# A change to a kernel

A Trainium2 kernel in raw Bass. Each change is traced through the code before it is run; then its result is given, and at the end why.

## The inputs

From the reference program:

~~~python
D_MODEL = 1024
BATCH = 1
SEQ = 256
DEPTH = 2
EPS = 1e-6
D_FF = 2816
CONV_WIDTH = 4
D_RG = D_MODEL // 2
RG_BLOCKS = 8
RG_C = 8.0
ML_HEADS = 4
D_ML = D_MODEL // 2
ML_HEAD_DIM = D_ML // ML_HEADS
ML_CHUNK = 128
D_AB_IN = 2 * D_RG + 4 * D_ML + 2 * ML_HEADS
NSA_HEADS = 16
NSA_GROUPS = 4
NSA_HEAD_DIM = 64
NSA_KV = NSA_GROUPS * NSA_HEAD_DIM
NSA_WIDTH = NSA_HEADS * NSA_HEAD_DIM
CMP_BLOCK = 32
CMP_STRIDE = 16
CMP_HIDDEN = 256
SEL_BLOCK = 64
SEL_TOPN = 8
WINDOW = 256
NSA_QBLOCK = 64
NSA_BRANCHES = 3
D_NSA_IN = NSA_WIDTH + 6 * NSA_KV + NSA_BRANCHES * NSA_HEADS
FORCED_SCORE = 1e6
N_EVEN = (DEPTH + 1) // 2
N_ODD = DEPTH // 2
DEPTH_2 = 1
CTX_LEN = 256
GRID_W = 64
POOL_WINDOWS = (2, 4, 8, 16)
POOL_WIDTH = D_MODEL // 2
POOL_GROUP = POOL_WIDTH // len(POOL_WINDOWS)
RET_HEADS = 4
RET_DK = 128
RET_DV = 256
RET_CHUNK = 128
ROPE_BASE = 10000.0
QK_WIDTH = RET_HEADS * RET_DK
V_WIDTH = RET_HEADS * RET_DV
OFF_POOL = 0
OFF_Q = OFF_POOL + POOL_WIDTH
def setup_inputs(seed=0):
    out = dict(first_inputs(seed))
    for name, value in second_inputs(seed + 1).items():
        if name != "x":
            out[name + "_2"] = value
    return out
def setup_inputs(seed=0):
    import zlib
    import numpy as np
    out = dict(_drawn_inputs(seed))
    spreads = {}
    factors = {'rg_b_r': 27.541,
     'rg_b_i': 8.0,
     'ml_conv_b': 5.144,
     'ml_b_i': 64.0,
     'nsa_pe_k': 8.0,
     'nsa_k_b1': 39.263,
     'nsa_v_b1': 7.943,
     'nsa_b_gate': 4.309,
     'norm_mix_g_2': 7.103,
     'norm_ffn_g_2': 36.376,
     'pool_scale_2': 3.134,
     'ret_norm_g_2': 24.036,
     'final_g_2': 7.757}
    for name, (base, spread) in spreads.items():
        noise = np.random.default_rng([zlib.crc32(name.encode()), seed]).standard_normal(out[name].shape)
        drawn = base * np.exp(spread * noise) if base else spread * noise
        out[name] = __import__('jax').numpy.asarray(drawn.astype(out[name].dtype))
    for name, factor in factors.items():
        out[name] = (out[name] * factor).astype(out[name].dtype)
    return out
~~~

## The kernel

This version passes the check below. Parts that the changes do not touch are left out, as marked.

~~~python
import concourse.bass as bass
from concourse import mybir
import numpy as np
from contextlib import ExitStack
F32 = mybir.dt.float32
F32R = mybir.dt.float32r
F16 = mybir.dt.float16
U32 = mybir.dt.uint32
ALU = mybir.AluOpType
ACT = mybir.ActivationFunctionType
AX = mybir.AxisListType
P = 128
T = 256
TT = T // P
D = 1024
KD = D // P
# ... lines 17 to 21 left out
RAW, SPLIT = 6, 3
# ... lines 23 to 49 left out
WHOLE = {*(G_QUERY - i for i in range(1, 5)), *(G_NSA + n for n in (5, 6, 7, 8)),
# ... lines 51 to 53 left out
        self.sem, self.base = sem, 0
    def at(self, n):
        return self.sem, n + self.base
# ... lines 57 to 63 left out
class Arena:
    def __init__(self, nc, tag, start, end):
        self.nc, self.tag, self.at, self.end = nc, tag, start, end
    def __call__(self, name, cols, parts=P, dt=F32):
        size = (cols * (2 if dt == F16 else 4) + 31) // 32 * 32
        t = self.nc.alloc_sbuf_tensor_at(f"{self.tag}_{name}", [parts, cols], dt, offset=self.at)
        self.at += size
        assert self.at <= self.end, (self.tag, name, self.at, self.end)
        return t[:, :]
def sbuf_plan(nc):
    base = (nc.sbuf_base + 31) // 32 * 32
    end = nc.sbuf_usable_end // 32 * 32
    ring_end = base + (RAW + 2 * SPLIT) * TILE * 4
    keep = end - (3 * 8192 + 4256)
    return base, ring_end, keep, end
class Modulation:
    def __init__(self, kernel):
        self.k = kernel
        self.at = kernel.ring_end + 80384
# ... lines 83 to 88 left out
        self.rows, self.spill = work("rows", 2 * D), work("spill", D)
# ... lines 90 to 98 left out
    def place(self, n):
# ... lines 100 to 102 left out
    def load_rows(self, sp, part):
        rows = self.cond_rows(part)
        if COLUMNS[part][0]:
            sp.wait_ge(*self.summed.at(self.sums(COLUMNS[part][0])))
        sp.dma_start(rows, self.k.dram["cond_rows"][:, 0:rows.shape[1]].partition_broadcast(P).rearrange("p a d -> p (a d)")
                     ).then_inc(self.rows_here.sem, 16)
    def make_rows(self, act, part):
        at = list(COLUMNS).index(part) + 1
        act.wait_ge(*self.rows_here.at(16 * at))
        self.k.nc.scalar.activation(self.cond_rows(part), self.cond_rows(part), ACT.Silu).then_inc(self.rows_made.sem, 1)
    def load_column(self, sp, n):
# ... lines 114 to 117 left out
        sp.dma_start(self.place(n), self.k.dram["ada_cols"][n]).then_inc(self.here[n % SLOTS].sem, 16)
    def column(self, dve, n, part):
        rows = self.cond_rows(part)
        if n == COLUMNS[part][0]:
            dve.wait_ge(*self.rows_made.at(list(COLUMNS).index(part) + 1))
# ... lines 123 to 127 left out
    def keep(self, act, at):
# ... lines 129 to 152 left out
class Context:
# ... lines 154 to 158 left out
        self.rows = work("in", TT * D).rearrange("p (t d) -> p t d", t=TT)
# ... lines 160 to 162 left out
        work.at = kernel.ring_end + 80 * 1024
# ... lines 164 to 181 left out
    def scalar_rows(self, act):
# ... lines 183 to 188 left out
        s_.activation(self.ss, self.ss, ACT.Sqrt, scale=1.0 / D, bias=self.k.eps).then_inc(self.var.sem, 1)
# ... lines 190 to 192 left out
        v_, k = self.k.nc.vector, self.k
# ... lines 194 to 198 left out
        for n, (part, s, g) in enumerate(((1, 0, 6), (1, 1, 6), (4, 0, 7))):
# ... lines 200 to 221 left out
    def vector_columns(self, dve):
        v_, g = self.k.nc.vector, self.k
# ... lines 224 to 228 left out
        def lows(b):
            dve.wait_ge(*self.high.at(2 * b + 2))
            for k in (2 * b, 2 * b + 1):
                v_.tensor_tensor(self.hcT[1][:, k, :], self.turned_part(k), self.hcT[0][:, k, :].bitcast(F32), ALU.subtract
                                 ).then_inc(self.low.sem, 1)
# ... lines 234 to 239 left out
class Kernel:
    def __init__(self, nc, dram, out):
        self.nc, self.dram, self.out = nc, dram, out
        self.ctx = ExitStack()
        self.base, self.ring_end, self.keep, self.end = sbuf_plan(nc)
        rings = Arena(nc, "ring", self.base, self.ring_end)
        self.raw = rings("raw", RAW * TILE)
        self.high = rings("high", SPLIT * TILE, dt=F32R)
        self.low = rings("low", SPLIT * TILE, dt=F32R)
        keep = Arena(nc, "keep", self.keep, self.end)
        self.x = keep("x", KD * T).rearrange("p (k t) -> p k t", k=KD)
        self.xw = Arena(nc, "alias", keep.at, keep.at + 8192)("xT", KD * T).rearrange("p (k t) -> p k t", k=KD)
        self.spare_at = keep.at + 8192
        self.xT = tuple(keep(f"xT{n}", KD * T, dt=F32R).rearrange("p (k t) -> p k t", k=KD) for n in ("high", "low"))
# ... lines 254 to 264 left out
        self.banks = self.ctx.enter_context(nc.psum_tensor("bank", [P, 8 * 512], F32))
# ... lines 266 to 269 left out
        self.retired, self.blocks, self.update, self.closing = [], ExitStack(), None, None
# ... lines 271 to 314 left out
        at = (n - N_TILES + 4) % RAW * TILE
        return self.raw[:, at:at + TILE]
    def parts(self, n):
        at = (self.highs(n) - (N_TILES - len(WHOLE)) + 1) % SPLIT * TILE
# ... lines 319 to 353 left out
        cut = slice(0, self.width(n))
        self.nc.scalar.activation(self.parts(n)[0][:, cut], self.raw_slot(n)[:, cut], ACT.Copy).then_inc(self.high_done.sem, 1)
    def make_lows(self, pool, used_end):
        end = min(used_end + SPLIT, self.first + self.tiles)
        def low(n, loop=0):
# ... lines 359 to 383 left out
    def loads(self, sp, used_end, end=None):
        end = end or min([used_end + SPLIT + RAW, self.first + self.tiles] + [w + RAW for w in WHOLE if w >= used_end])
# ... lines 386 to 418 left out
        v_ = self.nc.vector
# ... lines 420 to 584 left out
    def ffn(self, g0, gain, part, beside=None, skip=0, early=None):
        nc, ps = self.nc, self.psum
        v_, s_ = nc.vector, nc.scalar
# ... lines 588 to 600 left out
        N = FFN_GROUPS
# ... lines 602 to 635 left out
        def _(pe):
            def gate_up(i, second, loop):
# ... lines 638 to 641 left out
                high, low = self.parts(n)
# ... lines 643 to 659 left out
            def down(i, loop, start, stop):
                n = tile_d(i)
                self.need(pe, n, 3 * loop)
                high, low = self.parts(n)
                pe.wait_ge(*hlow.at(loop + (i + 1)))
                for j in range(KD):
                    for f in range(2):
                        at = slice(f * D + j * P, f * D + (j + 1) * P)
                        last = self.product(ps[4 + j // 2][:, (j % 2) * T:(j % 2 + 1) * T], (high[:, at], low[:, at]),
# ... lines 669 to 694 left out
            if beside:
                pe.wait_ge(*hlow.at(N))
                beside.tensor(pe)
            down(N - 1, 0, False, True)
        @self.block.scalar
        def _(act):
            if first:
# ... lines 702 to 706 left out
                for k in range(KD):
# ... lines 708 to 710 left out
                    s_.activation(self.xT[0][:, k, :], self.x[:, k, :], ACT.Copy, scale=gain[:, k:k + 1]).then_inc(self.xhigh.sem, 1)
# ... lines 712 to 745 left out
            mod.make_rows(act, part)
# ... lines 747 to 749 left out
            if beside:
                beside.scalar_rows(act)
            step(N - 1)
            if beside:
                beside.scalar_columns(act)
        @self.block.vector
        def _(dve):
            if first:
                link = Chain(dve, self.dve_chain)
                def weights(i, k):
                    high, low = self.parts(g0 + i)
# ... lines 761 to 765 left out
                    v_.tensor_tensor(low[:, at], self.raw_slot(g0 + i)[:, at], high[:, at].bitcast(F32), ALU.subtract
                                     ).then_inc((self.first_low if k < 3 else self.low_done).sem, 1)
                for k in range(KD):
                    weights(k // 4, k % 4)
                    dve.wait_ge(*self.xhigh.at(k + 1))
                    v_.scalar_tensor_tensor(self.xT[1][:, k, :], self.x[:, k, :], gain[:, k:k + 1],
                                            self.xT[0][:, k, :].bitcast(F32), ALU.mult, ALU.subtract).then_inc(self.xlow.sem, 1)
# ... lines 773 to 789 left out
            def step(i, loop=0):
# ... lines 791 to 798 left out
                v_.tensor_tensor(h[1], pair(i, 1), h[0].bitcast(F32), ALU.subtract).then_inc(hlow.sem, 1)
# ... lines 800 to 803 left out
            for n in columns(1):
                mod.column(dve, n, part)
            for turn in range(TURNS):
                for i in (2, 3):
                    step(i, turn * 2)
                    for n in columns(i + 2 * turn):
                        mod.column(dve, n, part)
                    if first:
                        self.prepare_vector_later(dve, i + 2 * turn)
            if beside:
                beside.vector_rows(dve)
            step(N - 1)
            if beside:
                beside.vector_columns(dve)
# ... lines 818 to 826 left out
        self.update, self.closing = ("half", 4, None), tile_d(N - 1)
# ... lines 828 to 874 left out
    def rows_product(self, pe, g0, tile, actT, kn, banks, done):
        for k in range(kn):
            w = self.ring_tile(pe, g0, tile + k // 2)
            for t in range(TT):
                for half in range(2):
                    at = (k % 2) * D + half * 512
# ... lines 881 to 888 left out
    def ab_constants(self):
        work = Arena(self.nc, "abc", self.ring_end + 20 * 1024, self.keep)
# ... lines 891 to 897 left out
        self.wif_parts = tuple(work(f"wif{n}", 36 * KD, dt=F32R).rearrange("p (k f) -> p k f", f=36) for n in ("high", "low"))
# ... lines 899 to 912 left out
    def prepare_vector(self, dve):
        v_, link = self.nc.vector, Chain(dve, self.dve_chain)
# ... lines 915 to 919 left out
        v_.scalar_tensor_tensor(y, s1, -1.0, mx, ALU.mult, ALU.subtract).then_inc(self.lam1.sem, 1)
        dve.wait_ge(*self.wsplit.at(1))
        v_.tensor_tensor(self.wif_parts[1], self.wif, self.wif_parts[0].bitcast(F32), ALU.subtract).then_inc(self.wsplit.sem, 1)
    def prepare_vector_later(self, dve, group):
        v_, link = self.nc.vector, Chain(dve, self.dve_chain)
# ... lines 925 to 936 left out
    def ab(self):
        nc, ps, G = self.nc, self.psum, G_AB
        v_, s_ = nc.vector, nc.scalar
# ... lines 940 to 945 left out
        xs = work("xs", TT * D).rearrange("p (t d) -> p t d", t=TT)
# ... lines 947 to 949 left out
        work.at = self.constants_end
# ... lines 951 to 966 left out
        def over(name, at, n, parts=P, dt=F32):
            return Arena(nc, f"abo_{name}", at, self.keep)(name, n, parts=parts, dt=dt)
# ... lines 969 to 972 left out
        yA = tuple(over(f"y{n}", qk_at + 64 + 4096 * i, 4 * T, dt=F32R).rearrange("p (c t) -> p c t", c=4)
                   for i, n in enumerate(("high", "low")))
        yB = self.xT
# ... lines 976 to 980 left out
        done, freed, tapped, conv, z, ifs, rows, silus, gelu = self.counters(
            "ab_done", "ab_freed", "ab_tapped", "ab_conv", "ab_padded", "ab_if", "ab_rows", "ab_silu", "ab_gelu")
# ... lines 983 to 1004 left out
        def _(pool):
            g_ = nc.gpsimd
            pool.wait_ge(*mod.summed.at(mod.sums(COLUMNS["1A"][-1] + 1)))
            g_.memset(xa[:, :, 0:3], 0.0).then_inc(z.sem, 1)
            g_.memset(qk[:, :, 0:3], 0.0).then_inc(z.sem, 1)
            g_.memset(v1[:, :, :, 128:129], 1.0).then_inc(z.sem, 1)
            g_.memset(ones, 1.0).then_inc(z.sem, 1)
            self.make_lows(pool, G + AB_RG + 1 - SPLIT)
            pool.wait_ge(*xch.at(1))
            g_.tensor_tensor(xc_parts[1], xc, xc_parts[0].bitcast(F32), ALU.subtract).then_inc(xcl.sem, 1)
            self.make_lows(pool, G + 17)
        @self.block.tensor
        def _(pe):
            def unit(n):
# ... lines 1019 to 1021 left out
                self.stationary_cols(bank(n)[:, 0:T], w, n % 2, self.xT, pe if n == 0 else None,
# ... lines 1023 to 1025 left out
            def rows_half(n, half, between={}):
# ... lines 1027 to 1029 left out
                for k in range(4 * half, 4 * half + 4):
# ... lines 1031 to 1033 left out
                    for t in range(TT):
                        last = self.mm(bank(n + t)[:, :], self.cut(self.xT, slice(None), k, slice(t * P, (t + 1) * P)),
# ... lines 1036 to 1049 left out
            def out_tile(i):
                w = self.ring_tile(pe, G, AB_OUT[i])
                for j in range(KD):
                    for kk in range(2):
                        at = kk * D + j * P
# ... lines 1055 to 1066 left out
            for k in range(KD):
                last = self.mm(ps[5][0:36, 0:T], self.cut(wif_parts, slice(None), k), self.cut(self.xT, slice(None), k),
# ... lines 1069 to 1252 left out
        def _(dve):
# ... lines 1254 to 1288 left out
            v_.scalar_tensor_tensor(ex, mnP, 2.0, fr, ALU.mult, ALU.subtract).then_inc(r1.sem, 1)
# ... lines 1290 to 1294 left out
            link(v_.tensor_tensor_scan(cumP, mnP, ex, 0.0, ALU.add, ALU.subtract))
            v_.tensor_tensor(al, ir, cumP, ALU.subtract)
            link(v_.tensor_tensor(mnP, ir, cumP, ALU.subtract))
# ... lines 1298 to 1300 left out
            v_.tensor_tensor(mn, cumP, ex, ALU.subtract).then_inc(r4.sem, 1)
# ... lines 1302 to 1350 left out
            v_.tensor_tensor(yA[1], r, yA[0].bitcast(F32), ALU.subtract).then_inc(ydone.sem, 1)
# ... lines 1352 to 1361 left out
            for c in range(4):
                dve.wait_ge(*yhigh.at(2 * (c // 2) + 2))
                v_.scalar_tensor_tensor(yB[1][:, 4 + c, :], ps[c // 2][:, (c % 2) * T:(c % 2 + 1) * T],
                                        cols[:, 3, c:c + 1], yB[0][:, 4 + c, :].bitcast(F32), ALU.mult, ALU.subtract
# ... lines 1366 to 1368 left out
        self.update, self.closing = ("one", 4, None), G + AB_OUT[3]
    def nsa_constants(self):
        work = Arena(self.nc, "nsac", self.ring_end + 20 * 1024, self.keep)
# ... lines 1372 to 1385 left out
    def nsa(self):
        nc, ps, G = self.nc, self.psum, G_NSA
        v_, s_ = nc.vector, nc.scalar
# ... lines 1389 to 1395 left out
        work.at = self.nsa_small_end
# ... lines 1397 to 1416 left out
        gw_parts = tuple(work(f"gw{n}", 384, dt=F32R).rearrange("p (k n) -> p k n", k=KD) for n in ("high", "low"))
# ... lines 1418 to 1433 left out
        before = lambda n: max([m for m in range(n) if BANK[m] == BANK[n]], default=-1)
# ... lines 1435 to 1440 left out
        def _(pool):
            g_ = nc.gpsimd
            pool.wait_ge(*self.added.at(KD))
            self.clear_retired()
            g_.memset(causal[:, P:T], 0.0).then_inc(z.sem, 1)
            for i in range(2):
                g_.memset(XP[i][1][:, 64, :], 0.0).then_inc(z.sem, 1)
                g_.memset(hid[i].rearrange("p c g n -> p (c g n)"), 0.0).then_inc(z.sem, 1)
            g_.memset(kbd.rearrange("p a b n -> p (a b n)"), 0.0).then_inc(z.sem, 1)
            self.make_lows(pool, G + 2)
            pool.wait_ge(*small.at(16 * 9))
            for i in range(2):
                pool.wait_ge(*fd.at(2 * i + 2))
                for m in range(2):
                    at = pe_[:, 16 * i + 8 * m:16 * i + 8 * m + 8].unsqueeze(1).to_broadcast([P, 64, 8])
                    g_.tensor_tensor(XP[i][m][:, 0:64, :], X[i].rearrange("p g (n j) -> p (g n) j", j=8), at, ALU.add
                                     ).then_inc(positions.sem, 1)
            self.make_lows(pool, G + 12)
            for n in range(NS):
                pool.wait_ge(*scoef.at(n + 1))
                for b, t, cut in ((0, 0, slice(0, P)), (0, 1, slice(P, 384)), (1, 0, slice(0, P))):
                    w = SB[n % 4][:, b, cut]
                    last = g_.tensor_scalar(w, w, coef[n % 4][:, 2 * t + b:2 * t + b + 1], 1.0, ALU.mult, ALU.mult)
# ... lines 1464 to 1466 left out
        def _(pe):
            def project(n):
# ... lines 1469 to 1471 left out
                self.stationary_cols(bank(n)[:, 0:T], w, n % 2, self.xT, pe if n == 0 else None,
# ... lines 1473 to 1498 left out
            for k in range(KD):
                last = self.mm(ps[4][0:48, 0:T], self.cut(gw_parts, slice(None), k), self.cut(self.xT, slice(None), k),
# ... lines 1501 to 1569 left out
            self.moving_cols(pe, [ps[1 + t][:, :] for t in range(TT)], G, 12, self.xT, vdone,
# ... lines 1571 to 1620 left out
            self.cols_product(pe, G, 14, self.xT, KD, 4, olow)
        @self.block.scalar
        def _(act):
# ... lines 1624 to 1632 left out
            g2 = gates.rearrange("p t h b -> p (t h b)")
# ... lines 1634 to 1659 left out
            s_.activation(g2, g2, ACT.Sigmoid).then_inc(gated.sem, 1)
# ... lines 1661 to 1684 left out
            def o_high(j):
                act.wait_ge(*spv.at(4 * j + 4))
                for k in (2 * j, 2 * j + 1):
                    s_.activation(self.xT[0][:, k, :], ps[j][:, (k % 2) * T:(k % 2 + 1) * T], ACT.Copy).then_inc(ohigh.sem, 1)
# ... lines 1689 to 1705 left out
        def _(dve):
# ... lines 1707 to 1709 left out
            v_.tensor_tensor(gw_parts[1], gw, gw_parts[0].bitcast(F32), ALU.subtract).then_inc(gsplit.sem, 1)
# ... lines 1711 to 1755 left out
            v_.tensor_tensor(flat, flat, mx.unsqueeze(2).to_broadcast([P, 32, 16]), ALU.subtract).then_inc(mxs.sem, 1)
# ... lines 1757 to 1786 left out
            def o_low(j):
                dve.wait_ge(*ohigh.at(2 * j + 2))
                for k in (2 * j, 2 * j + 1):
                    v_.tensor_tensor(self.xT[1][:, k, :], ps[j][:, (k % 2) * T:(k % 2 + 1) * T],
                                     self.xT[0][:, k, :].bitcast(F32), ALU.subtract).then_inc(olow.sem, 1)
# ... lines 1792 to 1814 left out
        self.update, self.closing = ("one", 4, None), G + 17
# ... lines 1816 to 1820 left out
        v_ = self.nc.vector
# ... lines 1822 to 1830 left out
        v_ = self.nc.vector
# ... lines 1832 to 1837 left out
    def gate_row(self, part, banks):
        for k in range(KD):
            last = self.nc.tensor.matmul(self.psum[banks[k // 4]][:, (k % 4) * P:(k % 4 + 1) * P],
                                         self.modT[:, 8 * part + k, 0:1].to_broadcast([P, P]), self.ident,
                                         start=True, stop=True)
        return last
    def second(self):
        nc, ps, G = self.nc, self.psum, G_SECOND
        v_, s_ = nc.vector, nc.scalar
# ... lines 1847 to 1849 left out
        def at(name, kb, cols, dt=F32):
            return Arena(nc, f"mix2_{name}", self.ring_end + 1024 * kb - 64 * (kb >= 16), self.keep)(name, cols, dt=dt)
# ... lines 1852 to 1875 left out
        S = at("S", 72, 2048).rearrange("p (s h e) -> p s h e", s=2, h=4)
# ... lines 1877 to 1885 left out
        both, shaped, lgy, lge, lgr = self.counters("s2_root_both", "s2_shaped", "s2_lgy", "s2_lge", "s2_lg")
# ... lines 1887 to 1893 left out
        def _(sp):
            self.loads(sp, G + 3, end=G + 12)
# ... lines 1896 to 1907 left out
        def _(pe):
            def unit(n):
                v, b, who = units[n]
                if n == 0:
                    pe.wait_ge(*c.low.at(4))
                if n >= 2:
                    pe.wait_ge(*freed.at(2 * n - 2))
                self.moving_cols(pe, [ps[(2 * n + t) % 4][:, :] for t in range(TT)], G, 2 * v, hcT if who == "c" else self.xT,
                                 done, n + 1 == NU or units[n + 1][0] != v, {0: c.low, FIRST_X: self.xlow}.get(n),
# ... lines 1917 to 1921 left out
            def column(n):
# ... lines 1923 to 1928 left out
                self.stationary_cols(ps[n % 4][:, 0:T], w, n % 2, self.xT, None,
# ... lines 1930 to 2030 left out
        def _(act):
# ... lines 2032 to 2065 left out
            s_.activation(R2, R2, ACT.Sqrt, scale=1.0 / D, bias=self.eps).then_inc(self.var.sem, 1)
# ... lines 2067 to 2069 left out
            for k in range(KD):
                act.wait_ge(*shaped.at(k + 1))
                s_.activation(self.xT[0][:, k, :], sq[:, k, :], ACT.Identity, bias=self.modT[:, k, 0:1]).then_inc(self.xhigh.sem, 1)
# ... lines 2073 to 2092 left out
            self.modulation.keep(act, at)
# ... lines 2094 to 2167 left out
        def _(dve):
# ... lines 2169 to 2181 left out
            def low(k):
                dve.wait_ge(*self.xhigh.at(k + 1))
                v_.scalar_tensor_tensor(self.xT[1][:, k, :], sq[:, k, :], self.modT[:, k, 0:1], self.xT[0][:, k, :].bitcast(F32),
                                        ALU.add, ALU.subtract).then_inc(self.xlow.sem, 1)
            for k in range(KD):
                v_.scalar_tensor_tensor(sq[:, k, :], self.x[:, k, :], self.gA[:, 3, k:k + 1], R2, ALU.mult, ALU.mult
                                        ).then_inc(shaped.sem, 1)
                if k:
                    low(k - 1)
            low(KD - 1)
# ... lines 2192 to 2194 left out
            v_.scalar_tensor_tensor(y, s1, -1.0, mx, ALU.mult, ALU.subtract).then_inc(lgy.sem, 1)
# ... lines 2196 to 2207 left out
            for t in range(TT):
# ... lines 2209 to 2214 left out
                v_.tensor_tensor(lo, ra, rb, ALU.subtract)
# ... lines 2216 to 2255 left out
            for t in range(TT):
                for h in range(4):
                    n = 4 * t + h
                    last = v_.tensor_scalar(yv[:, t, h, :], yv[:, t, h, :], mv[:, n, 0:1], mv[:, n, 1:2], ALU.subtract, ALU.mult)
            last.then_inc(yn.sem, 1)
            for g in range(4):
                dve.wait_ge(*phigh.at(2 * (g // 2) + 2))
                v_.scalar_tensor_tensor(mT[1][:, g, :], ps[6 + g // 2][:, (g % 2) * T:(g % 2 + 1) * T], pscale[:, g:g + 1],
                                        mT[0][:, g, :].bitcast(F32), ALU.mult, ALU.subtract).then_inc(plow.sem, 1)
            dve.wait_ge(*gfree.at(8))
            def retained_low(b):
                dve.wait_ge(*rhigh.at(2 * b + 2))
                for k in (2 * b, 2 * b + 1):
                    v_.tensor_tensor(rT[1][:, k, :], ps[4 + b][:, (k % 2) * T:(k % 2 + 1) * T], rT[0][:, k, :].bitcast(F32),
                                     ALU.subtract).then_inc(rlow.sem, 1)
# ... lines 2271 to 2283 left out
            def merged_low(b):
                dve.wait_ge(*mhigh.at(b + 1))
                v_.tensor_tensor(two(mgT[1], b), ps[b][:, :], two(mgT[0], b).bitcast(F32), ALU.subtract).then_inc(mlow.sem, 2)
# ... lines 2287 to 2301 left out
        self.update, self.closing = ("gate", 4, self.modT[:, 16:24, 0]), G + OUT + 3
    def peer(self):
        nc, ps, G, mod = self.nc, self.psum, G_PEER, self.modulation
        v_, s_, g_ = nc.vector, nc.scalar, nc.gpsimd
        self.begin_stage()
        N = PEER_KEYS
        N0, EXP_AT, TURN_AT, GATE_AT = 39, 32, 36, 104
        DENSE, PICKED, CHUNK = 192, 64, 8
        QUADS = DENSE // 4
        PICKS = PEER_HEADS * PEER_TOPK // 2
        a_at = self.keep - N * T * 4 + 2048
        side = Arena(nc, "peerS", self.base, self.base + 4 * TILE * 4)
        high = side("high", 2 * D, dt=F32R).rearrange("p (s n) -> p s n", s=2)
        low = side("low", 2 * D, dt=F32R).rearrange("p (s n) -> p s n", s=2)
        g2 = Arena(nc, "peerG2", side.at, a_at)("g2", D)
        units_at = side.at
        O1 = side("O1", 16 * P)
        third = Arena(nc, "peerS3", side.at, a_at)
        third = [third(n, D, dt=F32R) for n in ("high", "low")]
        side.at += 16 * P * 4
        side = Arena(nc, "peerS2", side.at, a_at)
        xraw = side("raw", 3 * D).rearrange("p (s n) -> p s n", s=3)
# ... lines 2324 to 2329 left out
        MAIN_HIGH, PACKED, MAIN_LOW = slice(0, P), slice(P, 2 * P), slice(2 * P, 3 * P)
        after = Arena(nc, "peerA", a_at, self.keep)
        A = after("A", N * DENSE).rearrange("p (n t) -> p n t", t=DENSE)
        rows = [after(f"row{i}", D) for i in range(4)]
        raw_more = [after(f"raw{i}", D) for i in range(2)]
        after.at = self.ring_end + 32 * 1024 + 46 * 1024 + 64
        apart = after("apart", 2 * CHUNK * PICKED).rearrange("p (b n t) -> p b n t", b=2, n=CHUNK)
        row_of, place_of = (after(name, PICKS, dt=U32) for name in ("row_of", "place_of"))
        acts, share = after("acts", PICKS), after("share", PICKS)
# ... lines 2339 to 2346 stand in the diff
            place = (m - (0 if m < 96 else 96 if m < N + 13 else N + 13)) % deep
            raw_before.append(max((k for k in range(m) if raw_place[k] == place), default=None))
            raw_count.append(raw_place.count(place) + 1)
            raw_place.append(place)
        def raw_of(m):
            if m >= 2 * N - 2:
                return last_raw[:, m % 2, :]
            s = raw_place[m]
            return xraw[:, s, :] if s < 3 else raw_more[s - 3]
        def halves_of(m, part):
            if m == 2 * N - 1:
# ... lines 2358 to 2364 stand in the diff
        keys = at("keys", 0, TILE)
        mod.rows = [at(f"row{i}", 8 + 2 * i, 512) for i in range(2)]
        small = at("small", 12, 32)
        jot_, bias = small[:, 0:16], small[:, 16:24]
        xs = at("xs", 16, KD * T).rearrange("p (k t) -> p k t", k=KD)
        qT = at("qT", 16, 16 * T).rearrange("p (c t) -> p c t", c=16)
        rank = Arena(nc, "peerR", self.ring_end + 32 * 1024, self.ring_end + 32 * 1024 + 46 * 1024 + 64)
        sc = rank("sc", 32 * P).rearrange("p (r n) -> p r n", r=32)
        spare = rank("spare", 8 * P).rearrange("p (r n) -> p r n", r=8)
# ... lines 2374 to 2389 left out
        (last_high,) = self.counters("ex_last_high")
# ... lines 2391 to 2397 left out
        SHARED, FIRST_PICK, LAST_PICK, HELP_AT = N + 2, 11, 122, 98
# ... lines 2399 to 2404 left out
        def left_on_dve(m):
            n = m - SHARED
            if m < SHARED:
                return m >= HELP_AT and m % 2 == 0
            return n < FIRST_PICK or n < LAST_PICK and (n - FIRST_PICK) % 7 in (2, 4, 6)
        def low_made(m, h):
            if h and m >= SHARED:
                return low_right.at(m - SHARED + 1)
            mine = sum(left_on_dve(i) for i in range(m + 1))
            if not h and left_on_dve(m):
                return low_left.at(mine)
            return made_low.at((2 * m + h + 1 if m < SHARED else SHARED + m + 1) - mine)
        counted, shared, row_used, moved_up, folded = self.counters("pk_counted", "pk_shared", "pk_row_used", "pk_moved", "pk_folded")
# ... lines 2418 to 2420 left out
        picked_sum = self.banks[:, 2 * 512:4 * 512]
# ... lines 2422 to 2432 left out
        xturned, xcopied, banked, weighed, tailed, meaned, root2, inverted, finaled, ended_act, ended_dve, last_low = self.counters(
# ... lines 2434 to 2436 left out
        x_rows = self.x.rearrange("p k t -> p (k t)").rearrange("p (t d) -> p t d", t=TT)
# ... lines 2438 to 2441 left out
        final, spill = O1[:, D:2 * D], rows[2]
        units = Arena(nc, "peerU", units_at, units_at + 4 * TILE * 2)
        uhigh, ulow, ucol = (units(n, 16 * P, dt=F16).rearrange("p (q n) -> p q n", q=16) for n in ("high", "low", "col"))
# ... lines 2445 to 2452 left out
        def _(sp):
# ... lines 2454 to 2459 left out
            for m in range(2 * N):
                if m in (2 * N - 24, 2 * N - 18):
                    last = 2 * N - 2 if m == 2 * N - 24 else 2 * N - 1
                    sp.wait_ge(*gal.at(12))
                    sp.dma_start(raw_of(last), experts[last % N, :, D:]).then_inc(loaded[6 + last % 2].sem, 16)
# ... lines 2465 to 2470 left out
                if before is not None:
                    for h in range(2):
                        sp.wait_ge(*low_made(before, h))
                half = slice(0, D) if m < N else slice(D, 2 * D)
                sp.dma_start(raw_of(m), experts[m % N, :, half]).then_inc(loaded[raw_place[m]].sem, 16)
# ... lines 2476 to 2483 left out
                    sp.wait_ge(*gc.at(2))
                    sp.dma_start(final, self.dram["final_g"].partition_broadcast(P).rearrange("p a d -> p (a d)")
                                 ).then_inc(here_final.sem, 16)
            for i, t in enumerate(ORDER):
                for h in (1, 0):
                    sp.wait_ge(*(ended_act, ended_dve)[h].at(i + 1))
                    sp.dma_start(self.out[0, t * P:(t + 1) * P, h * 512:(h + 1) * 512], xt[:, t, h, :]).then_inc(stored.sem, 16)
            sp.wait_ge(*stored.at(64))
# ... lines 2492 to 2497 stand in the diff
                        pool.wait_ge(*made_high.at(2 * m + h + 1))
                        if picks_at(m - SHARED):
                            pool.wait_ge(*low_made(m - 1, 1))
                        g_.tensor_tensor(halves_of(m, 1)[:, cut], raw_of(m)[:, cut], halves_of(m, 0)[:, cut].bitcast(F32),
                                         ALU.subtract).then_inc(made_low.sem, 1)
                if m == 8:
                    g_.iota(token[:, 0:1].bitcast(U32), [[1, 1]], base=0, channel_multiplier=1).then_inc(counted.sem, 1)
                if m < N - 8:
# ... lines 2506 to 2510 left out
                        pool.wait_ge(*aside_here[b].at(16 * N // CHUNK // 2))
                for i in places_at(m - N if m < N + 4 else max(m - SHARED, 4)):
                    if i >= 16 and i % 8 == 0:
                        pool.wait_ge(*shared.at(i // 8))
                    g_.indirect_dma_start(acts[:, i:i + 1], None, aside.rearrange("p n (t o) -> (p n t) o", o=1),
                                          bass.IndirectOffsetOnAxis(place_of[:, i:i + 1], 0)).then_inc(acts_here[i // 8 % 2].sem, 16)
                for i in rows_at(m - N if m < N else max(m - SHARED, 0)):
                    if i >= 4:
# ... lines 2519 to 2524 stand in the diff
                pool.wait_ge(*weighted_up.at(h + 1))
                g_.tensor_tensor(x_rows[0:PICKED, 1, half], x_rows[0:PICKED, 1, half], rows[3][0:PICKED, half], ALU.add
                                 ).then_inc(added_up.sem, 1)
            pool.wait_ge(*here_final.at(16))
            for i, t in enumerate(ORDER):
                pool.wait_ge(*tailed.at(2 * i + 1))
                g_.tensor_tensor(xt[:, t, 0, :], xt[:, t, 0, :], final[:, 0:512], ALU.mult).then_inc(finaled.sem, 1)
        @self.block.tensor
        def _(pe):
# ... lines 2534 to 2543 left out
            def up(n, halves=range(2)):
# ... lines 2545 to 2548 left out
                for h in halves:
                    pe.wait_ge(*low_made(n, h))
                    for k in range(4 * h, 4 * h + 4):
                        last = self.product(ps[n % 2][:, 0:T], [u[:, n % 2, k * P:(k + 1) * P] for u in (high, low)],
                                            [x[:, k, :] for x in self.xT], k == 0, k == KD - 1)
# ... lines 2554 to 2566 left out
            def down(n):
                m = N + n
                pe.wait_ge(*gal.at(n // 2 + 1))
                for h in range(2):
                    pe.wait_ge(*low_made(m, h))
                    main(n, h, n == 0, False)
                    packed(n, h, n == 0, False).then_inc(used.sem, 1)
            def main(n, h, start, stop):
                return self.product(ps[4 + h][:, :], [cell(n)[:, part] for part in (MAIN_HIGH, MAIN_LOW)],
                                    [halves_of(N + n, i)[:, h * 512:(h + 1) * 512] for i in range(2)], start, stop)
            def packed(n, h, start, stop):
                for i in range(2):
                    last = nc.tensor.matmul(ps[6 + h][:, :], cell(n)[:, PACKED], halves_of(N + n, i)[:, h * 512:(h + 1) * 512],
# ... lines 2580 to 2589 left out
            for k in range(KD):
                pe.wait_ge(*xlow.at(k + 1))
                for n in range(2):
                    last = self.mm(ps[n][:, 0:T], self.cut(w, slice(None), slice(k * 256 + n * P, k * 256 + (n + 1) * P)),
                                   self.cut(self.xT, slice(None), k), k == 0, k == KD - 1)
# ... lines 2595 to 2599 left out
            for n in range(2, 16):
                if n >= 4:
                    pe.wait_ge(*freed.at(n - 3))
                self.stationary_cols(ps[n % 4][:, 0:T], self.ring_tile(pe, G_QUERY, n // 2), n % 2, self.xT).then_inc(done.sem, 1)
# ... lines 2604 to 2652 left out
            for h in range(2):
                for n in (N - 3, N - 2, N - 1):
                    if h == 0:
                        pe.wait_ge(*gal.at(n // 2 + 1))
                    pe.wait_ge(*(last_low.at(h + 1) if n == N - 1 else low_made(N + n, h)))
# ... lines 2658 to 2664 left out
        def _(act):
# ... lines 2666 to 2671 left out
            def split(m, h):
# ... lines 2673 to 2680 left out
                s_.activation(halves_of(m, 0)[:, cut], raw_of(m)[:, cut], ACT.Copy).then_inc(made_high.sem, 1)
            def split_last():
                m = 2 * N - 1
                act.wait_ge(*tile_here(m))
                for h in range(2):
                    cut = slice(h * 512, (h + 1) * 512)
                    s_.activation(halves_of(m, 0)[:, cut], raw_of(m)[:, cut], ACT.Copy).then_inc(last_high.sem, 1)
# ... lines 2688 to 2710 left out
            def split_weighted(p):
                n = 2 * p + 1
                if p >= 2:
                    act.wait_ge(*used.at(2 * N + 2 * (n - 4) + 2))
                if weighted(n):
                    act.wait_ge(*upmult.at(n - N0 - 1))
                s_.activation(cells(p)[:, :, 0:DENSE], A[:, n - 1:n + 1, :], ACT.Copy)
                if p in (2, 3):
                    act.wait_ge(*upmult.at(N - N0 - 2))
                elif p >= 4:
                    act.wait_ge(*gal.at(p - 1))
                s_.activation(raw_cells(p), A[:, n - 1:n + 1, :], ACT.Copy).then_inc(gah.sem, 1)
# ... lines 2723 to 2728 left out
            for k in range(KD):
                act.wait_ge(*scaled.at(k + 1))
                s_.activation(self.xT[0][:, k, :], xs[:, k, :], ACT.Identity, bias=self.modT[:, 24 + k, 0:1]).then_inc(xhigh.sem, 1)
# ... lines 2732 to 2753 left out
            for n in range(N):
# ... lines 2755 to 2770 left out
                if n == GATE_AT:
                    act.wait_ge(*gr.at(1))
                    for b in range(2):
                        s_.activation(g2[:, b * 512:(b + 1) * 512], ps[2 + b][:, :], ACT.Copy).then_inc(gc.sem, 1)
                if n == N - 3:
                    act.wait_ge(*wmult.at(QUADS))
                    split_weighted(0)
                    split_weighted(1)
                split(n + 3, 0)
            split(N + 2, 1)
            for m in (N + 3, N + 4):
                for h in range(2):
# ... lines 2783 to 2790 stand in the diff
                    act.wait_ge(*row_used.at(PICKS))
                    s_.activation(rows[0][PICKED:, :], picked_sum[0:PICKED, :], ACT.Copy).then_inc(moved_up.sem, 1)
                if n == N - 12:
                    split_last()
                if n == N - 8:
                    s_.activation(self.stat[:, 23:24], self.eps, ACT.Sqrt)
            def square(i):
                t, cut = PIECES[i]
                act.wait_ge(*(added_up.at(i + 1) if t else weighed.at(i - 1)))
                s_.activation(spill[:, cut], x_rows[:, t, cut], ACT.Square, scale=1.0 / 32,
# ... lines 2801 to 2807 left out
            for h in range(2):
                act.wait_ge(*banked.at(h + 1))
                s_.activation(rows[1][0:PICKED, h * 512:(h + 1) * 512], ps[6 + h][PICKED:, :], ACT.Copy).then_inc(moved_up.sem, 1)
# ... lines 2811 to 2824 left out
        def _(dve):
# ... lines 2826 to 2842 left out
            def index_picked():
                dve.wait_ge(*tk3.at(1))
                dve.wait_ge(*counted.at(1))
                upper, lower = slice(0, PICKED), slice(PICKED, P)
                i1_, i2_, weight_ = (a[lower, 8:16].rearrange("p r k -> p (r k)") for a in (i1, i2, weight))
                row_, place_ = (eq.rearrange("p r k j -> p (r k j)")[lower, j * P:(j + 1) * P] for j in range(2))
                v_.tensor_scalar(token[:, 1:2], token[:, 0:1].bitcast(U32), 1.0, -float(PICKED), ALU.mult, ALU.add)
# ... lines 2850 to 2852 left out
                link(v_.tensor_scalar(place_, place_, float(PICKED), token[lower, 1:2], ALU.mult, ALU.add))
# ... lines 2854 to 2885 left out
            def x_low(k):
                dve.wait_ge(*xhigh.at(k + 1))
                v_.scalar_tensor_tensor(self.xT[1][:, k, :], xs[:, k, :], self.modT[:, 24 + k, 0:1],
                                        self.xT[0][:, k, :].bitcast(F32), ALU.add, ALU.subtract).then_inc(xlow.sem, 1)
# ... lines 2890 to 2902 left out
            for b in range(4):
# ... lines 2904 to 2910 left out
                if b == 3:
                    for t in range(TT):
                        sums = best.rearrange("p (b t h) k -> p t b h k", b=4, t=TT)[:, t]
                        v_.tensor_tensor(weight[:, 8 * t:8 * t + 8].rearrange("p (b h) k -> p b h k", b=4), sums,
                                         sums[:, :, :, 0:1].to_broadcast([P, 4, 2, 16]), ALU.subtract).then_inc(tk1.sem, 1)
# ... lines 2916 to 2924 left out
                for part, (which, out) in enumerate(((hi, i1), (lo, i2))):
                    link(v_.tensor_tensor(eq, which[:, r].unsqueeze(3).to_broadcast([P, 4, 16, 16]), jot_there if b else jot,
                                          ALU.is_equal))
                    link(v_.tensor_tensor(eq, eq, ids[:, r, part, :].unsqueeze(2).to_broadcast([P, 4, 16, 16]), ALU.mult))
# ... lines 2929 to 2941 left out
            v_.tensor_tensor(GL, GT, GH, ALU.subtract).then_inc(wpart.sem, 1)
# ... lines 2943 to 2947 left out
            def split_low(p):
                dve.wait_ge(*gah.at(p + 1))
                for place, tokens in ((slice(DENSE, 2 * P), slice(P, DENSE)), (MAIN_LOW, MAIN_HIGH)):
                    last = v_.tensor_tensor(cells(p)[:, :, place], raw_cells(p)[:, :, tokens], cells(p)[:, :, tokens].bitcast(F32),
                                            ALU.subtract)
                last.then_inc(gal.sem, 1)
            def low_half_of(m, h):
                cut = slice(h * 512, (h + 1) * 512)
                dve.wait_ge(*made_high.at(2 * m + h + 1))
                v_.tensor_tensor(halves_of(m, 1)[:, cut], raw_of(m)[:, cut], halves_of(m, 0)[:, cut].bitcast(F32), ALU.subtract
                                 ).then_inc((low_left, low_right)[h].sem, 1)
            for n in range(N0, N):
                if weighted(n):
                    weigh_up(n)
                if n + 2 < SHARED and left_on_dve(n + 2):
# ... lines 2963 to 2983 left out
            def pick(i):
# ... lines 2985 to 2987 left out
                if i == 0:
                    ins = v_.tensor_scalar(picked_sum, rows[0], share[:, 0:1], None, ALU.mult)
                else:
                    dve.wait_ge(*row_used.at(i))
                    ins = v_.scalar_tensor_tensor(picked_sum, rows[i % 4], share[:, i:i + 1], picked_sum, ALU.mult, ALU.add)
                ins.then_inc(row_used.sem, 1)
            for n in range(N):
                m = SHARED + n
                for i in picks_at(n):
                    pick(i)
                if m < 2 * N - 1 and left_on_dve(m):
                    low_half_of(m, 0)
                if n % 2 == 0 and n >= 4:
# ... lines 3001 to 3022 stand in the diff
                    o = ps[6 + h][tokens, :]
                    dve.wait_ge(*moved_up.at(h + 2))
                    link(v_.tensor_tensor(o, o, rows[1][tokens, half], ALU.add))
                    v_.tensor_tensor(rows[3][tokens, half], o, g2[tokens, half], ALU.mult).then_inc(weighted_up.sem, 1)
                    return
                dve.wait_ge(*banked.at(3 + h))
                o = ps[4 + h][:, :]
                link(v_.tensor_tensor(o, o, g2[:, half], ALU.mult))
                for piece, cut in PIECES:
                    if piece == 0 and cut.start // 512 == h:
                        w = x_rows[:, 0, cut]
# ... lines 3034 to 3083 left out
def rows_tiles(w):
    r = w.shape[0] // 256
    return [w[256 * i:256 * (i + 1)].reshape(2, P, D).transpose(1, 0, 2).reshape(P, TILE) for i in range(r)]
# ... lines 3087 to 3094 left out
        both = np.concatenate([w_gu[:, 256 * i:256 * (i + 1)], w_gu[:, D_FF + 256 * i:D_FF + 256 * (i + 1)]], 1)
# ... lines 3096 to 3113 left out
def layout(x, ffn1_norm, ffn1_w_gu, ffn1_w_down, mix_norm, ffn2_norm, ffn2_w_gu, ffn2_w_down, ab_w_in,
# ... lines 3115 to 3123 left out
    for i, part in enumerate((0, 1, 4, 5, 6, 7, 2, 3)):
        ab_tiles[AB_IN[i]] = cols_block(ab, 256 * part, 256)
# ... lines 3126 to 3134 left out
    part = lambda i: nsa[:, 1024 + 256 * i:1024 + 256 * (i + 1)]
# ... lines 3136 to 3138 left out
    n_tiles = [cols_block(part(kv), 0, 256) for kv in (0, 1)]
    n_tiles += q_tiles[:3] + [w1_tiles[kv][half] for half in range(2) for kv in range(2)] + q_tiles[3:]
    n_tiles += [cols_block(part(2), 0, 256), cols_block(part(4), 0, 256)]
    n_tiles += tiles_of(cols_block(np.concatenate([part(3), part(5)], 1), 0, 512))
# ... lines 3143 to 3160 left out
    v = peer_v_2[0].reshape(P, P, D)
    experts = np.concatenate([u.transpose(1, 3, 2, 0).reshape(P, P, D), v.transpose(1, 0, 2)], 2)
# ... lines 3163 to 3176 left out
    seen = np.concatenate([causal, np.ones((P, P), np.float32), causal], 1)
# ... lines 3178 to 3193 left out
    rows = T // 64
# ... lines 3195 to 3211 left out
    return dict(
# ... lines 3213 to 3217 left out
        ada_cols=ada_w_2[0][:, :5 * D].T.reshape(40, P, D), cond_rows=np.concatenate([c_2[0], c_ctx_2])[None],
# ... lines 3219 to 3222 left out
OUT_SHAPE = (1, T, D)
# ... lines 3224 to 3237 left out
~~~

## The check

Each version is built for the chip and then run in the instruction-level simulator with its race detector on. The run must end, and the outputs must be finite and agree with the reference within bounds. A version can fail by a data race, a semaphore race, a deadlock, NaN or inf, wrong values, a read of memory that it has not written, or a refusal by the build. The simulator fills memory that was never written with NaN and refuses most reads of bytes that still belong to an earlier tile.

## Change 1, to the kernel above

~~~diff
--- before.py
+++ after.py
@@ -2339,8 +2339,12 @@
         token = after("token", 8)
         raw_more.append(apart.rearrange("p b n t -> p (b n t)"))
         aside = nc.dram_tensor("aside", [P, N, PICKED], F32, kind="Internal").ap()
-        last_tile = Arena(nc, "peerL", a_at, self.keep)("last", 2 * D, dt=F32R).rearrange("p (s n) -> p s n", s=2)
-        last_raw = Arena(nc, "peerLR", a_at + 8192, self.keep)("raw", 2 * D).rearrange("p (s n) -> p s n", s=2)
+        last_at = a_at + (units_at - a_at) % 256
+        last_tile = Arena(nc, "peerL", last_at, self.keep)("last", 2 * D, dt=F32R).rearrange("p (s n) -> p s n", s=2)
+        last_raw = Arena(nc, "peerLR", last_at + 8192, self.keep)("raw", 2 * D).rearrange("p (s n) -> p s n", s=2)
+        beside_at = self.spare_at - KD * T * 4
+        beside = Arena(nc, "peerX", beside_at + (units_at - beside_at) % 256, self.end)
+        beside = [beside(n, 2 * D, dt=F32R) for n in ("high", "low")]
         raw_place, raw_count, raw_before = [], [], []
         for m in range(2 * N - 2):
             deep = 3 if m < 96 else 5 if m < N + 13 else 6
@@ -2358,7 +2362,7 @@
                 return last_tile[:, part, :]
             place = m % 2 if m < N else (m - N) % 5
             if place >= 3:
-                return self.xT[part].rearrange("p k t -> p (k t)")[:, (place - 3) * D:(place - 2) * D]
+                return beside[part][:, (place - 3) * D:(place - 2) * D]
             return third[part] if place == 2 else (high, low)[part][:, place, :]
         raw_cells = lambda p: ps[p % 2 + (2 if p < 2 else 0)][:, 0:2 * DENSE].rearrange("p (b t) -> p b t", b=2)
         at = lambda name, kb, cols: Arena(nc, f"peerT_{name}", self.ring_end + 1024 * kb - 64 * (kb >= 16), self.keep)(name, cols)
@@ -2492,6 +2496,12 @@
         @self.block.gpsimd
         def _(pool):
             for m in range(2 * N):
+                if m == SHARED + N - 9:
+                    for h in range(2):
+                        cut = slice(h * 512, (h + 1) * 512)
+                        pool.wait_ge(*last_high.at(h + 1))
+                        g_.tensor_tensor(last_tile[:, 1, cut], raw_of(2 * N - 1)[:, cut], last_tile[:, 0, cut].bitcast(F32),
+                                         ALU.subtract).then_inc(last_low.sem, 1)
                 for h in range(2):
                     if m < 2 * N - 1 and not (left_on_dve(m) if h == 0 else m >= SHARED):
                         cut = slice(h * 512, (h + 1) * 512)
@@ -2519,6 +2529,12 @@
                         pool.wait_ge(*row_used.at(i - 3))
                     g_.indirect_dma_start(rows[i % 4], None, experts.rearrange("n p (h d) -> (n p h) d", h=2),
                                           bass.IndirectOffsetOnAxis(row_of[:, i:i + 1], 0)).then_inc(row_here[i % 4].sem, 16)
+            both_halves = rows[2][PICKED:, :]
+            pool.wait_ge(*low_made(2 * N - 2, 0))
+            pool.wait_ge(*folded.at(1))
+            g_.tensor_tensor(both_halves, both_halves, g2[PICKED:, :], ALU.mult).then_inc(folded.sem, 1)
+            pool.wait_ge(*folded.at(2))
+            g_.tensor_tensor(x_rows[PICKED:, 1, :], both_halves, x_rows[PICKED:, 1, :], ALU.add).then_inc(folded.sem, 1)
             pool.wait_ge(*folded.at(3))
             for h in range(2):
                 half = slice(h * 512, (h + 1) * 512)
@@ -2783,8 +2799,10 @@
                     split(m, h)
             split(N + 5, 0)
             for n in range(N):
+                if n == 1:
+                    split_weighted(2)
                 split(N + n + 5, 1)
-                if n % 2 and n < N - 4:
+                if n % 2 and 1 < n < N - 4:
                     split_weighted((n + 3) // 2)
                 split(N + n + 6, 0)
                 if n == LAST_PICK - 1:
@@ -3001,22 +3019,9 @@
                     split_low(n // 2)
                 if m < 2 * N - 1:
                     low_half_of(m, 1)
-                both_halves = picked_sum[PICKED:, :]
-                if n == LAST_PICK + 1:
+                if n == LAST_PICK + 2:
                     dve.wait_ge(*moved_up.at(1))
-                    v_.tensor_tensor(both_halves, both_halves, rows[0][PICKED:, :], ALU.add).then_inc(folded.sem, 1)
-                if n == LAST_PICK + 2:
-                    dve.wait_ge(*folded.at(1))
-                    v_.tensor_tensor(both_halves, both_halves, g2[PICKED:, :], ALU.mult).then_inc(folded.sem, 1)
-                if n == LAST_PICK + 3:
-                    dve.wait_ge(*folded.at(2))
-                    v_.tensor_tensor(x_rows[PICKED:, 1, :], both_halves, x_rows[PICKED:, 1, :], ALU.add).then_inc(folded.sem, 1)
-                if n == N - 10:
-                    for h in range(2):
-                        m, cut = 2 * N - 1, slice(h * 512, (h + 1) * 512)
-                        dve.wait_ge(*last_high.at(h + 1))
-                        v_.tensor_tensor(halves_of(m, 1)[:, cut], raw_of(m)[:, cut], halves_of(m, 0)[:, cut].bitcast(F32),
-                                         ALU.subtract).then_inc(last_low.sem, 1)
+                    v_.tensor_tensor(rows[2][PICKED:, :], picked_sum[PICKED:, :], rows[0][PICKED:, :], ALU.add).then_inc(folded.sem, 1)
             def summed_up(t, h):
                 tokens, half = slice(0, PICKED if t else P), slice(h * 512, (h + 1) * 512)
                 if t:
~~~

### Trace

1. Hunks in order.
   - 2339: `last_tile` and `last_raw` move from `a_at` to `last_at`. A new pair `beside` (2·D F32R columns each) is placed at `spare_at - 8192`, rounded to the residue of `units_at` mod 256.
   - 2358: half slots 3 and 4 use `beside` instead of views of `self.xT`.
   - 2492: the GpSimd queue makes the low half of tile 255 at `m == SHARED + N - 9`, touching `last_high` and `last_low`.
   - 2519: GpSimd does the fold's multiply and add on `rows[2]`, `g2` and `x_rows`; `folded` goes to 2 and 3.
   - 2783: `split_weighted(2)` moves ahead of `split(N + 6, 1)`.
   - 3001: DVE keeps one fold add, now at `n == LAST_PICK + 2` and into `rows[2]`. Its last low is removed.

2. `last_at`. The shift is at most 255 bytes. A starts at `a_at` with rows of 192·4 = 768 bytes. The two buffers take 16384 bytes, ending inside row 21 (16128 to 16895). Shifted by 255 the end is 16639, still row 21. SP writes `last_raw` after `gal.at(12)`, which covers p = 0..11, that is rows 0..23. No new row is touched, so the old wait still covers the region.

3. `beside` bytes. `keep` holds x (8192), then xT high (8192), then xT low (8192). `spare_at` is `keep + 16384`, so `beside_at` is `keep + 8192`, the start of xT high. The pair takes 16384 bytes, exactly the two xT buffers when the shift is zero.
   - The shift is (base + 16384 − (end − 28832 + 8192)) mod 256 = (base − end + 160) mod 256, taking TILE as 2D = 2048. Base and end are known only as multiples of 32. If both were multiples of 256, the shift would be 160.
   - A nonzero shift puts the tail of the low part's slot 4 that many bytes past xT low, into the keep region's 4256 bytes of small tensors. Is something live there? Their allocations are in lines 254 to 264, left out. Which tensor comes first, and whether it is dead by tile N + 4, is not printed.
   - `beside` ends at most 255 bytes into those 4256, so the assertion against `self.end` holds.

4. The same shift at the low edge. Slot 3 formerly covered exactly k = 0..3 of xT; shifted, its end reaches into k = 4. Act writes slot 3 first for m = N + 3, after waits in lines 2673 to 2680, left out. A wait for all of `up(N-1)` covers this; a wait for its first half alone would not. `up` reads xT for both halves, and `split_weighted` counts 2N increments for the ups. This stays open, with nothing printed against it.

5. Pool's last low at m = 130 + 128 − 9 = 249. Can it block its own producer? `last_high` comes from Act at n = N − 12 = 116, after `split(249, 1)` and `split(250, 0)`.
   - Tile 250 takes half slot (250 − 128) % 5 = 2, last used by tile 245, so the first half of `down(117)` must finish. That needs lows of 245 and `gal.at(59)`.
   - Pool passed 245 before blocking. `split_weighted(58)` is at Act n = 113 and `split_low(58)` at DVE n = 116. Pool has already run its row fetches through m − SHARED = 118.
   - Raw place: SP's load of 250 waits on lows of the tile six earlier, 244, also done.
   - Tile 255's load sits at SP m = 238 behind `gal.at(12)`.
   - No cycle shows. `made_low` is untouched, and `last_low` still gets two increments, matching `last_low.at(h + 1)` on PE.

6. Operands of that subtraction: `raw_of(255)` is `last_raw[:, 1, :]` and `last_tile[:, 0]` is what `split_last` writes. All are SBUF, legal for GpSimd. Act waited `tile_here(255)` before incrementing `last_high`, so the loaded bytes are ordered too.

7. `split_weighted(2)` at n = 1. It has p = 2, n = 5, and waits `used.at(2N + 4)` = 260: the ups give 256 and `down(0)`, `down(1)` give four. Does `down(1)` need `split(N + 6, 1)`, now behind it? It needs lows of N + 1 = 129 and `gal.at(1)`; Act split 129 long before. Tile N + 6 uses half slot 1, the slot of tile N + 1, so reuse requires `down(1)` anyway. `upmult.at(87)` comes from the DVE loop over n = 39..127, whose high halves through tile 129 are already issued. Each p from 3 on is still called once, at n = 3, 5 and so on, so `gah` order is kept.

8. DVE fold at n = 124. Act at n = 121 waits `row_used.at(PICKS)` and increments `moved_up` after copying `picked_sum[0:64]` into `rows[0][64:]`. DVE waits `moved_up.at(1)`. This also orders its own last pick's write of `picked_sum` before the read, because Act waited for that pick's completion. The add has one PSUM input and one SBUF input, both starting at partition 64, and an SBUF output. The Trainium skill allows one PSUM tensor input on VectorE.

9. Is `rows[2]` free? It is a pick buffer; all picks are counted in `row_used`, and each pick follows its row's DMA. It is also `spill`, which Act writes in `square`. The printed condition is `added_up.at(i + 1) if t else weighed.at(i - 1)`, so pieces 0 and 1 are for t = 1. The first square therefore waits for `added_up.at(1)`, which Pool increments only after `folded.at(3)`. Later squares follow on Act's FIFO queue. Closed, given squares called in piece order; the calls are in left-out lines.

10. Pool fold. `folded`: DVE makes 1, Pool waits for 1 and makes 2, waits for 2 and makes 3, waits for 3. One increment is possible at each value. The Trainium skill says consecutive Pool instructions are no barrier between its cores; here every dependent pair has a wait between.
    - `rows[2]`, `g2` and `x_rows` are SBUF, so GpSimd may use them.
    - `g2` is written by Act at n = 104 of the earlier loop, before `moved_up` on the same FIFO queue, and `folded` carries that on. `g2` occupies the first D columns of O1; `final` is the second D columns, so the `final_g` load does not strike it.
    - `x_rows[PICKED:, 1, :]` has its writer in left-out lines. Its next printed reader, `square`, waits on `added_up`, which follows the fold.

11. `low_made(254, 0)`: n = 124 is at least `LAST_PICK`, so Pool makes it and the value is `made_low` at 130 + 254 + 1 minus DVE's share, Pool's own last count. It is reached before the wait, so no hang. The waits of the removed DVE block on `last_high` and `folded` went to Pool with their increments.

12. Weighing. Counts, cycles, operands and the `rows[2]` reuse close. The riskiest access is the shifted tail of `beside` past xT low: if the tensor there is still read, the outcome is a race or a refused read. The explicit arena end at `self.end` allows that spill, but no printed line shows a victim. On the printed lines the likelier outcome is a pass, with `if n >= 2`-style reuse not involved and `pool.wait_ge(*folded.at(3))` closing the riskiest visible access.

Verdict before the run: it passes the check (chance of passing: 64 in 100).

### Result

The version passed the check. It also gave the right result on a Trainium2 chip.

## Why change 1 passed

A near version failed with a data race:

~~~text
RaceCondition: Serialization hazard (Pool instruction with Q7 core 4 reading SBUF partitions 64-79 then Pool instruction with Q7 core 0 reading SBUF partitions 64-79): the earlier instruction is Pool instruction #927 and engine Pool is only synchronized with Pool instructions through #923 when the current instruction issues; two Q7 cores both reading, or both writing, the same 16 SBUF partitions at the same time can corrupt data and hang the Pool engine (seen on trn2 hardware). Make the Pool engine wait for the earlier instruction's completion before it issues the current one.
Earlier instruction:
[cut]
~~~

From that version to this one:

~~~diff
--- before.py
+++ after.py
@@ -2531,4 +2531,5 @@
                                           bass.IndirectOffsetOnAxis(row_of[:, i:i + 1], 0)).then_inc(row_here[i % 4].sem, 16)
             both_halves = rows[2][PICKED:, :]
+            pool.wait_ge(*low_made(2 * N - 2, 0))
             pool.wait_ge(*folded.at(1))
             g_.tensor_tensor(both_halves, both_halves, g2[PICKED:, :], ALU.mult).then_inc(folded.sem, 1)
~~~

The fragile place is the switch on the GpSimd queue from full-height subtractions to the fold on the upper 64 partitions. `g_.tensor_tensor(halves_of(m, 1)[:, cut], ...` starts at partition 0, so Q7 core 4 serves partitions 64-79. The fold's multiply on `rows[2][PICKED:, :]` starts at 64, so core 0 serves them. Two cores could then read the same 16 partitions at once.

The near version lacked only `pool.wait_ge(*low_made(2 * N - 2, 0))`. Its message shows that pairing: core 4 then core 0, both reading 64-79, with Pool synchronized only through #923 while the earlier instruction is #927. The pair is not named. Likely it is the first-half subtraction of tile 254 and the fold's multiply. `folded.at(1)` did not order them: it leads back to DVE's add, the picks and Act's copy, and no printed wait on that path needs tile 254's Pool-made low.

The added wait asks `made_low` for 385 minus DVE's share. Pool makes 260 + 125 such halves minus that share, so this is its last one. Afterwards `folded.at(2)` and `folded.at(3)` separate the remaining fold steps.

The trace in hindsight. The forecast was right, but the trace did not see the risk that the near run exposed. Step 11 recounted the deciding wait correctly and asked only whether it hangs, not what it prevents. Step 10 checked data dependence between Pool instructions and missed that different start partitions put two cores on the same partitions.

Step 12 is false in "`pool.wait_ge(*folded.at(3))` closing the riskiest visible access": the access it names is the tail of `beside`, in the second half of a low tile, which DVE writes (`low_half_of(m, 1)`) and PE reads; `folded.at(3)` orders only the fold. The riskiest visible switch is closed by `low_made(2 * N - 2, 0)`.

The pass settles, for the checker, the open doubts of steps 3 and 4, which rested on left-out lines, as did parts of 9 and 10. The chip result was right too.

To carry over. When work moved to GpSimd starts at a different partition from the Pool instruction before it, map each operand's partitions to cores from its own start, and look for a wait on the earlier instruction's completion even where no data passes between them.
